# A change to a kernel

A Trainium2 kernel in raw Bass. Each change is traced through the code before it is run; then its result is given, and at the end why.

## The inputs

From the reference program:

~~~python
D_MODEL = 1024
BATCH = 1
SEQ = 256
DEPTH = 2
REL_BUCKETS = 32
REL_MAX_EXACT = 16
REL_MAX_DIST = 128
ATTN_HEADS = 8
GLA_HEADS = 4
GLA_DK = 64
GLA_DV = 128
GLA_RANK = 16
GLA_TAU = 16.0
GLA_CHUNK = 64
SWA_HEADS = ATTN_HEADS
SWA_KV_HEADS = 2
SWA_DH = 64
SWA_WINDOW = 128
MOBA_HEADS = ATTN_HEADS
MOBA_KV_HEADS = 2
MOBA_DH = 128
MOBA_BLOCK = 256
MOBA_TOPK = 3
MOBA_Q_CHUNK = 32
EPS = 1e-6
A_WIDTH = GLA_HEADS * GLA_DV
B_WIDTH = SWA_HEADS * SWA_DH
C_WIDTH = MOBA_HEADS * MOBA_DH
EVEN_WIDTH = A_WIDTH + B_WIDTH
EVEN_SPLITS = (GLA_HEADS * GLA_DK, GLA_HEADS * GLA_DK, A_WIDTH, GLA_RANK, A_WIDTH,
               B_WIDTH, SWA_KV_HEADS * SWA_DH, SWA_KV_HEADS * SWA_DH, B_WIDTH)
EVEN_COLS = 2832
ODD_SPLITS = (C_WIDTH, MOBA_KV_HEADS * MOBA_DH, MOBA_KV_HEADS * MOBA_DH, C_WIDTH)
ODD_COLS = 2560
N_EVEN = (DEPTH + 1) // 2
N_ODD = DEPTH // 2
PLE_DIM = 256
N_EVEN_2 = (DEPTH + 1) // 2
N_ODD_2 = DEPTH // 2
DA_HEADS = 4
DA_HEAD_DIM = 64
ROPE_THETA = 500000.0
def setup_inputs(seed=0):
    out = dict(first_inputs(seed))
    for name, value in second_inputs(seed + 1).items():
        if name != "x":
            out[name + "_2"] = value
    for name, value in third_inputs(seed + 2).items():
        if name != "x":
            out[name + "_3"] = value
    return out
def setup_inputs(seed=0):
    import zlib
    import numpy as np
    out = dict(_drawn_inputs(seed))
    spreads = {}
    factors = {'c_ln_b_2': 2.748,
     'attn_norm_g_3': 2.7,
     'mla_q_norm_g_3': 8.0,
     'mla_kv_norm_g_3': 8.0,
     'ffn_norm_g_3': 4.087,
     'final_norm_g_3': 2.979}
    for name, (base, spread) in spreads.items():
        noise = np.random.default_rng([zlib.crc32(name.encode()), seed]).standard_normal(out[name].shape)
        drawn = base * np.exp(spread * noise) if base else spread * noise
        out[name] = jnp.asarray(drawn.astype(out[name].dtype))
    for name, factor in factors.items():
        out[name] = (out[name] * factor).astype(out[name].dtype)
    return out
~~~

## The kernel

This version passes the check below. Parts that the changes do not touch are left out, as marked.

~~~python
import concourse.bass as bass
from concourse import mybir
F32 = mybir.dt.float32
F32R = mybir.dt.float32r
I32 = mybir.dt.int32
U32 = mybir.dt.uint32
ALU = mybir.AluOpType
ACT = mybir.ActivationFunctionType
AX_X = mybir.AxisListType.X
ENG = mybir.EngineType
ds = bass.ds
P = 128
D = 1024
KT = D // P
SEQ = 256
NT = SEQ // P
# ... lines 17 to 25 left out
NEXP = 8
TOPK3 = 64
NEG = -1.0e30
SLOTS = 128
# ... lines 30 to 44 left out
    for name, width in fields:
        table[name] = (at, width)
        at += width
    return table, at
# ... lines 49 to 55 stand in the diff
    ("final2", 8))
ROWS, N_ROWS = layout(("gla", P), ("subln", P), ("sinks", 8), ("lambda", 256), ("freq", 8))
WIDE_ROWS = ("final1", "lng", "lnb", "final2", "final3")
class Prog:
# ... lines 60 to 66 left out
        other.chunk, other.again = self.chunk, AHEAD + MOE_CHUNKS
        return other
    def tell(self, ins, sem):
        ins.then_inc(sem, 1)
        self.sent[sem.num] = self.sent.get(sem.num, 0) + 1
    def told(self, sem):
        return sem, self.sent[sem.num]
    def next(self, sem, by=1):
        self.passed[sem.num] = self.passed.get(sem.num, 0) + by
        return sem, self.passed[sem.num]
    def step(self, ins):
        self.tell(ins, self.own)
    def join(self):
        self.e.wait_ge(*self.told(self.own))
def last_layer(X):
    return 1 + NEXP + (NEXP if X.again else 0)
class Flow:
    def __init__(self, nc, name):
        def sem(what):
            return nc.alloc_semaphore(f"{name}_{what}")
        self.landed = [[sem(f"landed{k}_{half}") for half in range(2)] for k in range(RING)]
        self.high_made, self.split, self.used = sem("high_made"), sem("split"), sem("used")
        self.silu, self.acted, self.act_turned = sem("silu"), sem("acted"), sem("act_turned")
        self.act_high, self.act_low = sem("act_high"), sem("act_low")
        self.chosen, self.product, self.part_high, self.part_low = (
            sem("chosen"), sem("product_made"), sem("part_high"), sem("part_low"))
        self.weighted, self.w_turned, self.gates_made, self.spread_made, self.kept = (
# ... lines 94 to 108 stand in the diff
        def buf(name, shape, dtype=F32):
            return nc.alloc_sbuf_tensor(name, shape, dtype)
        self.ring = buf("ring", [P, RING, CHUNK])
        self.high = buf("high", [P, RING, CHUNK], F32R)
        self.low = buf("low", [P, RING, CHUNK], F32R)
# ... lines 114 to 121 left out
        self.mix = buf("mix", [P, NT, D])
        work_at = nc.sbuf_base
        self.work = buf("work", [P, WORK])
        self.spread = nc.alloc_sbuf_tensor_at("spread", [P, NEXP, SEQ], F32R, offset=work_at + 4 * SPREAD)
        self.logit = buf("logit", [P, 2, NT, KEYS3])
        self.probT = buf("probT", [P, 2, NT * NT, P])
        self.probM = buf("probM", [META, 2, NT, P])
        self.small = buf("small", [P, 256])
        self.both_gains = self.small[:, 224:240]
# ... lines 131 to 139 stand in the diff
        at, width = CONSTS[name]
        return self.consts[0:rows, at:at + width]
    def col(self, name, k):
# ... lines 143 to 157 left out
    def tokens(self, lo, width):
# ... lines 159 to 163 left out
def stream_part(k, flow, first, last, offset):
    sp, stream = k.nc.sync, k.a["stream"]
    def load(n, turn):
        for half in range(2):
            if type(turn) is not int or n >= RING:
                sp.wait_ge(flow.split, turn * (2 * RING) + (2 * (n - RING) + half + 1))
            cols = slice(half * HALF, (half + 1) * HALF)
            sp.dma_start(k.ring[:, n % RING, cols], stream[turn * RING + (n + offset), :, cols]).then_inc(
# ... lines 172 to 178 left out
        with k.nc.Fori(0, turns, engines=(ENG.SP,)) as r:
# ... lines 180 to 184 left out
def split_high(A, k, flow, c, i=0, halves=(0, 1)):
    slot = c % RING
    for half in halves:
# ... lines 188 to 191 left out
        A.e.copy(k.high[:, slot, cols], k.ring[:, slot, cols]).then_inc(flow.high_made, 1)
def split_low(V, k, flow, c, i=0, halves=(0, 1)):
    slot = c % RING
    for half in halves:
        cols = slice(half * HALF, (half + 1) * HALF)
        V.e.wait_ge(flow.high_made, i * (2 * RING) + (2 * c + half + 1))
        V.e.tensor_tensor(k.low[:, slot, cols], k.ring[:, slot, cols], k.high[:, slot, cols].bitcast(F32),
                          ALU.subtract).then_inc(flow.split, 1)
def wait_split(T, flow, c, i=0):
    T.e.wait_ge(flow.split, i * (2 * RING) + (2 * c + 2))
# ... lines 202 to 205 left out
    T.e.matmul(out, x[0], w[0], start=start, stop=False, **more)
    T.e.matmul(out, x[0], w[1], start=False, stop=False, **more)
    return T.e.matmul(out, x[1], w[0], start=False, stop=stop, **more)
def split_high_next(A, k, c, halves=(0, 1)):
    if c < k.n_chunks + A.again:
        split_high(A, k, k.main, c, 0, halves)
def split_low_next(V, k, c, halves=(0, 1)):
# ... lines 213 to 217 left out
def turn_pe(T, k, src, tiles, k_tiles, freed="parts_low", at=0):
# ... lines 219 to 223 left out
        for n, kt in enumerate(ks):
# ... lines 225 to 236 left out
def turn_act(A, k, tiles, k_tiles, high, gain=None, at=0, k0=0):
    width = sum(tiles)
    for b, ks in enumerate(turn_banks(tiles, k_tiles)):
        A.e.wait_ge(*A.next(k.s["turned"]))
        for n, kt in enumerate(ks):
# ... lines 242 to 245 left out
def turn_dve(V, k, tiles, k_tiles, dst, gain=None, at=0, k0=0):
    width = sum(tiles)
    high, low = dst
    for b, ks in enumerate(turn_banks(tiles, k_tiles)):
        V.e.wait_ge(*V.next(k.s["parts_high"]))
        for n, kt in enumerate(ks):
# ... lines 252 to 255 left out
def parts_made(T, k):
    T.e.wait_ge(k.s["parts_low"], T.passed[k.s["parts_low"].num])
def preload(A, k, func):
    A.e.activation(k.small[0:1, 218:219], k.small[0:1, 216:217], func)
def newton(V, k, out, var, scratch, done=None):
    V.e.wait_ge(*V.next(k.s["root"]))
# ... lines 262 to 284 left out
        kt = 2 * b + n
        ins = T.e.transpose(k.ps[:, 4 + b, (n * NT + t) * P:(n * NT + t + 1) * P], k.h[:, t, kt * P:(kt + 1) * P],
                            k.const("ident"))
    return ins
def turn_pair(T, k, b, turned="turned"):
    turn_columns(T, k, b, 0)
    T.tell(turn_columns(T, k, b, 1), k.s[turned])
def turn_first(T, k, turned="turned"):
    turn_pair(T, k, 0, turned)
    turn_pair(T, k, 1, turned)
def turn_last(T, k, t, turned="turned"):
    for b in (2, 3):
        ins = turn_columns(T, k, b, t)
# ... lines 298 to 300 left out
    turn_dve(V, k, TWO, 4, k.xT, gain, at=4)
def turn_last_dve(V, k, gain):
    turn_dve(V, k, TWO, 4, tuple(part[:, 4:8, :] for part in k.xT), gain, at=6, k0=4)
def first_products(T, k, sem, bank):
    c = T.chunk
    high, low = k.xT
    parts = k.s["parts_low"]
    def products(t, kts):
        for kt in kts:
# ... lines 310 to 336 left out
def first_pairs_pe(T, k, tiles):
    c = T.chunk
    high, low = k.xT
# ... lines 340 to 353 left out
        for kt in range(KT):
# ... lines 355 to 361 left out
        ins = A.e.activation(k.work[:, SCR + t * 512:SCR + (t + 1) * 512], k.h[:, t, cols], ACT.Square,
                             accum_out=squares_of(k, 0)[:, 2 * half + t:2 * half + t + 1])
    return ins
def root_act(A, k, out):
    A.e.wait_ge(*A.next(k.s["var_made"]))
    A.tell(A.e.activation(out, var_of(k), ACT.Sqrt), k.s["root"])
def roots_act(A, k, twice):
    if twice:
        A.e.wait_ge(*A.next(k.s["gained"]))
# ... lines 371 to 376 left out
def deferred_act(A, k, gain, sem, first, last, twice=False, start=False):
    turn_act(A, k, TWO, 4, k.xT[0], gain, at=4)
    if start:
        split_high(A, k, k.main, A.chunk)
    A.e.wait_ge(sem, A.passed.get(sem.num, 0) + first)
# ... lines 382 to 384 left out
    if start:
        A.e.wait_ge(k.s["x_last"], 16)
    else:
        A.e.wait_ge(*A.next(sem, last))
# ... lines 389 to 393 left out
def scaled(A, k):
    A.e.wait_ge(*A.next(k.s["scaled"]))
def mean_dve(V, k):
    ss, var = squares_of(k, 0), var_of(k)
    V.e.wait_ge(*V.next(k.s["squared"]))
    V.step(V.e.tensor_tensor(var, ss[:, 0:2], ss[:, 2:4], ALU.add))
    V.join()
    V.tell(V.e.tensor_scalar(var, var, 1.0 / D, 1e-6, ALU.mult, ALU.add), k.s["var_made"])
# ... lines 402 to 406 left out
def scale_twice_dve(V, k):
    gained, r1, r = gained_of(k), first_scale_of(k), scale_of(k)
    V.e.wait_ge(*V.next(k.s["final_loaded"], 16))
    for t in range(NT):
        ins = V.e.tensor_tensor(gained[:, t, :], k.h[:, t, :], k.wide[:, 0, :], ALU.mult)
# ... lines 412 to 415 left out
    V.e.wait_ge(*V.next(k.s["squared"]))
# ... lines 417 to 420 left out
    V.tell(V.e.tensor_scalar(var, var, 1.0 / D, 1e-6, ALU.mult, ALU.add), k.s["var_made"])
    newton(V, k, r, var, tmp)
    V.join()
    V.tell(V.e.tensor_tensor(r, r, r1, ALU.mult), k.s["scaled"])
    V.e.wait_ge(*V.told(k.s["gained"]))
    for t in range(NT):
        V.step(V.e.tensor_scalar(k.h[:, t, :], gained[:, t, :], r1[:, t:t + 1], None, ALU.mult))
def load_row_act(A, k, name):
    at = WIDE_ROWS.index(name)
    A.e.dma_start(k.wide[:, 0, :], k.a["wide_rows"][:, at * D:(at + 1) * D].to_broadcast([P, D])).then_inc(
# ... lines 431 to 433 left out
def meta_square_act(A, k):
    A.e.wait_ge(k.s["spatial_loaded"], 64)
    A.tell(A.e.activation(k.work[0:META, 6144 + D:6144 + 2 * D], meta_of(k), ACT.Square,
                          accum_out=k.small[0:META, 52:53]), k.s["squared"])
def meta_var_dve(V, k):
    V.e.wait_ge(*V.next(k.s["squared"]))
    V.tell(V.e.tensor_scalar(k.small[0:META, 53:54], k.small[0:META, 52:53], 1.0 / D, 1e-6, ALU.mult, ALU.add),
           k.s["var_made"])
def meta_root_act(A, k):
    A.e.wait_ge(*A.next(k.s["var_made"]))
# ... lines 444 to 448 left out
    V.tell(V.e.tensor_scalar(meta_of(k), meta_of(k), r, None, ALU.mult), k.s["normed"])
def meta_pe(T, k):
    T.e.wait_ge(*T.next(k.s["normed"]))
    for kt in range(KT):
        ins = T.e.transpose(k.ps[:, 7, kt * META:(kt + 1) * META], meta_of(k)[:, kt * P:(kt + 1) * P],
                            k.const("ident", META)[:, 0:META])
    T.tell(ins, k.s["meta_turned"])
def meta_parts_dve(V, k):
    scaled_rows = k.work[:, 6144 + D:6144 + D + KT * META].rearrange("p (k m) -> p k m", k=KT)
    high, low = (part[:, :, SEQ:KEYS3] for part in k.xT)
    V.e.wait_ge(*V.next(k.s["meta_turned"]))
# ... lines 460 to 464 left out
    V.tell(V.e.tensor_tensor(low, scaled_rows, high.bitcast(F32), ALU.subtract), k.s["meta_parts"])
def gated_pe(T, k, flow, x, c0, u, y, between):
    ps = k.ps
    high, low = (part[:, 0:512].rearrange("p (f s) -> p f s", f=2) for part in k.smallT)
    act = k.area(SWI, 2, NT, P)
    ident = k.const("ident")
    def up(f, c, i=0, turned=None):
        wait_split(T, flow, c, i)
        for kt in range(KT):
# ... lines 474 to 477 left out
    def turn(f, i):
        T.e.wait_ge(flow.acted, i * 2 + (22 * u + f + 1))
        ins = T.e.transpose(ps[:, 6 + f, 0:P], act[:, f, 0, :], ident)
# ... lines 481 to 483 left out
        for half in range(2):
# ... lines 485 to 487 left out
    def turn_round(i, start=False):
        turn(0, i)
        up(0, c0 + 2, i, 1)
        wait_split(T, flow, c0 + 3, i)
        down(0, c0 + 3, i, start)
        down(1, c0 + 3, i, start).then_inc(flow.used, 1)
        up(1, c0 + 4, i)
# ... lines 495 to 500 stand in the diff
    turn(0, FG - 1)
    turn(1, FG - 1)
    between(1)
# ... lines 504 to 506 left out
def gated_act(A, k, flow, c0, u, split, between):
    ps, n = k.ps, P
    silu = k.area(SWI + 512, 2, NT, P)
    high = k.smallT[0][:, 0:512].rearrange("p (f s) -> p f s", f=2)
    hidden = ps[:, 4:6, :].rearrange("p f (t m w) -> p f t m w", t=NT, m=2)
    def activate(f, c, i, more):
        A.e.wait_ge(flow.used, i * RING + (c + 1))
        if type(more) is not int or u:
            A.e.wait_ge(flow.acted, more * 2 + (22 * u + f - 1))
        A.e.activation(silu[:, f, 0, :], hidden[:, f, 0, 0, :], ACT.Silu).then_inc(flow.silu, 1)
    def parts(f, i):
        A.e.wait_ge(flow.act_turned, i * 2 + (22 * u + f + 1))
        A.e.copy(high[:, f, 0:n], ps[:, 6 + f, 0:n]).then_inc(flow.act_high, 1)
# ... lines 520 to 536 left out
def gated_dve(V, k, flow, c0, u, split, between):
    ps, n = k.ps, P
    act, silu = k.area(SWI, 2, NT, P), k.area(SWI + 512, 2, NT, P)
    high, low = (part[:, 0:512].rearrange("p (f s) -> p f s", f=2) for part in k.smallT)
# ... lines 541 to 545 left out
    def parts(f, i):
        V.e.wait_ge(flow.act_high, i * 2 + (22 * u + f + 1))
        V.e.tensor_tensor(low[:, f, 0:n], ps[:, 6 + f, 0:n], high[:, f, 0:n].bitcast(F32), ALU.subtract).then_inc(
            flow.act_low, 1)
    split(V, k, flow, c0 + AHEAD)
    activate(0, 0)
# ... lines 552 to 557 stand in the diff
        parts(1, i)
        activate(0, i + 1)
        split(V, k, flow, c0 + 3 + AHEAD, i)
        split(V, k, flow, c0 + 4 + AHEAD, i)
# ... lines 562 to 571 left out
def dense_pe(T, k, u):
    high, low = k.xT
    flow, c0 = k.main, T.chunk
    acts = hidden_of(k)[2]
    sem, parts = k.s["added"], k.s["parts_low"]
    def products(f, c, m, kts):
        for kt in kts:
# ... lines 579 to 582 left out
    def first():
        T.e.wait_ge(flow.split, 2 * c0 + 1)
        T.e.wait_ge(sem, T.passed[sem.num] - 1)
# ... lines 586 to 588 left out
        T.e.wait_ge(sem, T.passed[sem.num])
# ... lines 590 to 597 left out
    def up(f, c, i=0):
# ... lines 599 to 602 left out
    def sums(f, t, half, c, start=False, stop=False):
# ... lines 604 to 621 left out
        return sums(1, t, half, c, stop=True)
# ... lines 623 to 625 left out
    T.e.wait_ge(*T.next(k.s["diagonal"]))
    for t in range(NT):
        ins = T.e.matmul(k.ps[:, 6, t * P:(t + 1) * P], k.const("tril")[:, P - 1:P].to_broadcast([P, P]),
                         scale_rows(k)[1][:, t, :], start=True, stop=True)
# ... lines 630 to 640 left out
    T.e.wait_ge(*T.next(k.s["ffn_added"], 2))
# ... lines 642 to 647 left out
def skip_split(A, k, flow, c, i=0):
    if type(i) is not int or c < k.n_chunks + A.again:
        split_high(A, k, flow, c, i)
def skip_split_low(V, k, flow, c, i=0):
    if type(i) is not int or c < k.n_chunks + V.again:
        split_low(V, k, flow, c, i)
def dense_act(A, k, u):
    flow, c0 = k.main, A.chunk
    places, sums, (high, low) = hidden_of(k)
# ... lines 657 to 659 left out
    def parts(f, i):
        A.e.wait_ge(flow.acted, i * 2 + (22 * u + f + 1))
        A.e.wait_ge(flow.used, i * RING + (c0 + 1))
        A.e.copy(high[:, f, :], places[:, f, :]).then_inc(flow.act_high, 1)
# ... lines 664 to 680 left out
def dense_dve(V, k, u):
    flow, c0 = k.main, V.chunk
    places, sums, (high, low) = hidden_of(k)
    spread, diagonal = scale_rows(k)
    def scale(f, i, c):
        V.e.wait_ge(flow.used, i * RING + c + 1)
        V.e.tensor_tensor(places[:, f, :], sums[:, f, 0, :], spread, ALU.mult).then_inc(flow.act_turned, 1)
# ... lines 688 to 690 left out
    def parts(f, i):
        V.e.wait_ge(flow.act_high, i * 2 + (22 * u + f + 1))
        V.e.tensor_tensor(low[:, f, :], places[:, f, :], high[:, f, :].bitcast(F32), ALU.subtract).then_inc(
            flow.act_low, 1)
    V.e.wait_ge(*V.told(k.s["scaled"]))
    for t in range(NT):
        ins = V.e.tensor_scalar(diagonal[:, t, :], k.const("ident"), scale_of(k)[:, t:t + 1], None, ALU.mult)
# ... lines 698 to 775 left out
def jobs_act(A, k, jobs, banks, part):
    for n in part:
        turned = A.next(k.s["heads_turned"])
# ... lines 779 to 781 left out
def jobs_dve(V, k, jobs, banks, part):
    for n in part:
        turned = V.next(k.s["heads_turned"])
        if n % 2 == 0:
            V.e.wait_ge(*turned)
            V.tell(V.e.tensor_copy(*job_copy(k, banks, n, jobs[n])), k.s["heads_v"])
# ... lines 788 to 790 left out
class Steps:
# ... lines 792 to 808 left out
    def got(self, k, h):
        bank, at = self.outs[h % 2]
        return k.ps[:, bank, at:at + NT * self.dv]
def step_pe(T, k, a, s):
    ident = k.const("ident")
# ... lines 814 to 821 left out
    if h >= 0:
# ... lines 823 to 826 left out
        for t in range(NT):
            out = a.got(k, h)[:, t * a.dv:(t + 1) * a.dv]
            last = len(a.blocks) - NT + t
            for b in range(last + 1):
                if a.blocks[b][1] == P:
                    left, n = k.probT[:, h % 2, n, :], n + 1
                else:
                    left = k.probM[:, h % 2, t, :]
# ... lines 835 to 837 left out
    if 0 <= h < a.heads:
        bank, at = a.prob[h % 2]
# ... lines 840 to 861 left out
        ins = A.e.activation(L, L, ACT.Exp, bias=nmax[:, s, t:t + 1], accum_out=total[:, s, t:t + 1])
    if a.sink is not None:
        ins = A.e.activation(extra[:, s, :], nmax[:, s, :], ACT.Exp, bias=a.sink(s))
    A.tell(ins, k.s["soft"])
def spread_act(A, k, a, s):
# ... lines 867 to 869 left out
    bank, at = a.prob[h % 2]
# ... lines 871 to 873 left out
    ins = A.e.copy(k.probT[:, h % 2, 0:3, :].rearrange("p b w -> p (b w)"), k.ps[:, bank, at:at + 3 * P])
    if a.meta:
        ins = A.e.copy(k.probM[:, h % 2, :, :].rearrange("p b w -> p (b w)"), a.meta_rows(k))
# ... lines 877 to 890 left out
        ins = V.e.tensor_reduce(nmax[:, s, t:t + 1], a.logits_of(k, s, t), AX_X, ALU.max, negate=True)
# ... lines 892 to 896 left out
        ins = V.e.tensor_scalar(nmax[:, s, :], extra[:, s, :], -1.0, None, ALU.mult)
# ... lines 898 to 913 left out
    ins = V.e.tensor_tensor(a.out(h), got, total[:, h, :].unsqueeze(2).to_broadcast([P, NT, a.dv]), ALU.mult)
# ... lines 915 to 917 left out
        ins = V.e.tensor_tensor(a.out(h), a.out(h), a.gate(h), ALU.mult)
# ... lines 919 to 951 left out
        ins = T.e.matmul(k.ps[0:8, 6 + kind, 0:BIAS], k.small[0:33, 192:200], bucket[:, kind, 0:BIAS],
                         start=True, stop=True)
# ... lines 954 to 974 left out
def chunk_pe(T, k, m, tiles, after=None):
    c = T.chunk
    high, low = k.xT
# ... lines 978 to 984 left out
        for kt in range(KT):
# ... lines 986 to 992 left out
def evac_act(A, k, dst, m, func=None, at=None, r=None):
# ... lines 994 to 997 left out
        ins = A.e.activation(dst[:, :, at:at + CW], got, func or ACT.Copy)
# ... lines 999 to 1003 left out
def half_pe(T, k, n, part):
    c, t, bank = T.chunk, n % NT, n % 3
    high, low = k.xT
# ... lines 1007 to 1010 left out
    for kt in range(2 * part, 2 * part + 2):
        at = 4 * (n // 4) + kt
        x = tuple(half[:, at, t * P:(t + 1) * P] for half in k.xT)
        ins = times(T, k.ps[:, bank, :], x, weights(k, c, kt * 512, 512), kt == 0, kt == 3)
# ... lines 1015 to 1027 left out
    V.tell(V.e.tensor_tensor(k.h[:, t, cols], k.h[:, t, cols], k.ps[:, n % 3, :], ALU.add), k.s["added"])
def last_halves_pe(T, k, router=False):
    added = k.s["added"]
# ... lines 1031 to 1062 left out
    V.tell(V.e.tensor_scalar(ss, ss, 1.0 / P, 1e-6, ALU.mult, ALU.add), k.s["var_made"])
# ... lines 1064 to 1079 left out
        self.up, self.downT = k.work[0:16, 4608:4864], k.work[0:16, 4864:5120]
# ... lines 1081 to 1115 left out
    for kt in range(KT):
        w = tuple(part[:, kt, :] for part in g.down_parts)
        ins = times(T, k.ps[0:16, 2, 0:SEQ], w, (k.xT[0][:, kt, 0:SEQ], k.xT[1][:, kt, 0:SEQ]), kt == 0, kt == KT - 1)
# ... lines 1119 to 1122 left out
        ins = T.e.matmul(k.ps[:, 3, t * 256:(t + 1) * 256], g.downT[:, t * P:(t + 1) * P], g.up, start=True, stop=True)
# ... lines 1124 to 1208 left out
    turn_pe(T, k, k.mix_tile, TWO, 4, at=1)
# ... lines 1210 to 1230 left out
    evac_act(A, k, g.pr, 0, r=r)
# ... lines 1232 to 1238 left out
    A.step(A.e.activation(g.t1, g.t1, ACT.Exp, scale=-1.0))
    A.join()
    A.tell(A.e.activation(g.t1, g.t1, ACT.Ln, bias=1.0), s["logged"])
    evac_act(A, k, g.pr, 1, r=r)
# ... lines 1243 to 1245 left out
    evac_act(A, k, g.pr, 2, r=r)
# ... lines 1247 to 1249 left out
    A.e.activation(g.t2, g.b, ACT.Exp, scale=-1.0)
# ... lines 1251 to 1575 left out
def weight_dve(V, k):
    lam = k.row("lambda").rearrange("p (a b d) -> p a b d", a=2, b=2)
    prod = k.wide[:, 1, 0:128].rearrange("p (a d) -> p a d", a=2)
# ... lines 1579 to 1779 left out
def ple_gate_pe(T, k, m):
    c = T.chunk
    high, low = k.xT
# ... lines 1783 to 1816 left out
def ple_act(A, k, gain, twice=False):
# ... lines 1818 to 1843 left out
    added = A.passed.get(k.s["prod_out"].num, 0)
# ... lines 1845 to 1969 left out
def spatial_dve(V, k):
# ... lines 1971 to 1982 left out
    V.e.wait_ge(k.s["spatial_loaded"], 64)
    V.e.wait_ge(*V.told(k.s["centred"]))
# ... lines 1985 to 1987 left out
    V.e.wait_ge(*V.next(k.s["var_sq"]))
# ... lines 1989 to 2000 left out
    def groups(pair):
        V.e.wait_ge(*V.next(k.s["gated_mm"]))
# ... lines 2003 to 2030 left out
class Route:
    def __init__(self, k):
        at = [MOE]
        def area(*shape):
            v = k.area(at[0], *shape)
            at[0] += shape[0] * (shape[1] if len(shape) == 2 else 1)
            return v
        self.rw, self.lg, self.top = area(KT, 8), area(NT, 8), area(NT, 8)
        self.idx, self.idf = area(NT, 8).bitcast(U32), area(NT, 8)
        self.gates, self.place, self.place2, self.chosen = area(NT, 8), area(NT, 9), area(NT, 9), area(NT, 8)
        self.pick, self.most, self.ones = area(NT, 8), area(2), area(P)
        self.more = self.most[:, 1:2].bitcast(I32)
        self.xs = k.proj[:, 0:KT * SEQ].rearrange("p (k s) -> p k s", k=KT)
def router_operand_act(A, k, half):
    xs = Route(k).xs
    A.e.wait_ge(k.s["heads_turned"], A.next(k.s["heads_turned"], 2)[1] - 1)
# ... lines 2047 to 2051 left out
def router_operand_dve(V, k, half):
    xs = Route(k).xs
    V.e.wait_ge(*V.next(k.s["heads_turned"], 2))
# ... lines 2055 to 2059 left out
def route_pe(T, k):
# ... lines 2061 to 2067 left out
    T.e.wait_ge(s["added"], T.passed[s["added"].num] - 1)
    turn_last(T, k, 0, "heads_turned")
    T.e.wait_ge(*T.next(s["router_loaded"], 16))
    T.e.wait_ge(*T.next(s["xs_act"]))
    T.e.wait_ge(*T.next(s["xs_dve"]))
    scores(range(4))
    T.e.wait_ge(s["added"], T.passed[s["added"].num])
    turn_last(T, k, 1, "heads_turned")
    T.e.wait_ge(*T.next(s["xs_act"]))
    T.e.wait_ge(*T.next(s["xs_dve"]))
    T.tell(scores(range(4, 8)), s["route_made"])
    T.e.wait_ge(*T.next(s["chosen_made"]))
# ... lines 2080 to 2085 left out
    T.e.wait_ge(*T.next(s["normed"]))
def route_act(A, k):
    r, s = Route(k), k.s
    A.e.dma_start(r.rw, k.a["router_w_2"][0].rearrange("(k p) e -> p k e", p=P)).then_inc(s["router_loaded"], 16)
    router_operand_act(A, k, 0)
    A.e.wait_ge(s["added"], A.passed[s["added"].num] + 6)
# ... lines 2092 to 2094 left out
    A.e.wait_ge(*A.next(s["added"], 8))
    A.join()
    A.tell(square_act(A, k, 1), s["squared"])
    root_act(A, k, scale_of(k))
    preload(A, k, ACT.Exp)
    scaled(A, k)
    for t in range(NT):
        ins = A.e.activation(k.mix[:, t, :], k.h[:, t, :], ACT.Copy, scale=scale_of(k)[:, t:t + 1])
# ... lines 2103 to 2108 stand in the diff
    scale_h_dve(V, k)
    V.e.wait_ge(*V.next(s["route_made"]))
    V.step(V.e.tensor_copy(r.lg, ps[:, 3, 0:16].rearrange("p (t e) -> p t e", t=NT)))
# ... lines 2112 to 2133 left out
    V.e.wait_ge(*V.next(s["expd"]))
# ... lines 2135 to 2145 left out
    V.e.wait_ge(*V.next(s["counted"]))
# ... lines 2147 to 2149 left out
    V.step(V.e.tensor_scalar(r.more, r.most[:, 0:1], 0.5, None, ALU.is_gt))
    V.step(V.e.tensor_scalar(r.place, r.place, 1.0, None, ALU.subtract))
    V.join()
    V.tell(V.e.tensor_scalar(r.place2, r.place, float(SLOTS), None, ALU.subtract), s["routed"])
class Moe:
# ... lines 2155 to 2160 stand in the diff
    def out(self, e):
        return self.outs[:, e * D:(e + 1) * D]
    def rows(self, e):
        return self.out(e).rearrange("p (n w) -> p n w", n=KT)
def slot_tokens(k, u):
    return tuple(part[:, :, u * SLOTS:(u + 1) * SLOTS] for part in k.xT)
# ... lines 2167 to 2172 left out
def moe_pe(T, k, flow, c0, u0, read=None):
    m, ps, kept = Moe(k), k.ps, (NEXP - 1 if T.again else 0)
    def gather(bank, n):
        for kt in range(4 * n, 4 * n + 4):
            for t in range(NT):
                ins = T.e.matmul(ps[:, bank, (kt % 4) * P:(kt % 4 + 1) * P], k.mix[:, t, kt * P:(kt + 1) * P],
                                 m.sel[:, t, :], start=(t == 0), stop=(t == NT - 1))
        T.tell(ins, flow.product)
    def turn_weighted(n):
        T.e.wait_ge(*T.next(flow.weighted))
        if n:
            T.e.wait_ge(*T.next(flow.spread_made))
        for g in range(8):
# ... lines 2186 to 2194 stand in the diff
        more = read()
    for e in range(NEXP):
        u = e % 2
        T.e.wait_ge(*T.next(flow.part_low, 2))
        if e >= 2:
            T.e.wait_ge(flow.kept, kept + e - 1)
# ... lines 2201 to 2212 stand in the diff
    T.e.wait_ge(*T.next(flow.spread_made))
    for e in range(NEXP):
        T.e.wait_ge(*T.next(flow.part_low))
# ... lines 2216 to 2226 left out
def moe_act(A, k, flow, c0, u0, read=None):
    m, ps, more = Moe(k), k.ps, None
    def high(u, bank, n):
        A.e.wait_ge(*A.next(flow.product))
        for kt in range(4 * n, 4 * n + 4):
            ins = A.e.activation(slot_tokens(k, u)[0][:, kt, :], ps[:, bank, (kt % 4) * P:(kt % 4 + 1) * P], ACT.Copy,
                                 scale=k.col("ffn1", kt))
        A.tell(ins, flow.part_high)
    def gates(n):
        A.e.wait_ge(*A.next(flow.w_turned))
        for e in range(4):
            ins = A.e.activation(k.work[:, SCR + e * SEQ:SCR + (e + 1) * SEQ],
                                 ps[:, e // 2, e % 2 * SEQ:(e % 2 + 1) * SEQ], ACT.Copy,
                                 accum_out=m.gate[:, 4 * n + e:4 * n + e + 1])
        if n:
            A.join()
# ... lines 2243 to 2253 stand in the diff
            gates(n)
            if n == 0:
                A.e.wait_ge(*A.told(flow.gates_made))
                rows(0, m.rows(0))
        gated_act(A, k, flow, c0 + e * FFN_CHUNKS, u0 + e, split_high, between)
        if e < NEXP - 1:
            A.e.wait_ge(flow.used, c0 + (e + 1) * FFN_CHUNKS)
            A.tell(A.e.copy(m.out(e), ps[:, 2 * u:2 * u + 2, :].rearrange("p b w -> p (b w)")), flow.kept)
        if e == 0 and read is not None:
            A.e.wait_ge(*A.next(k.s["routed"]))
            more = read()
    A.e.wait_ge(flow.used, c0 + MOE_CHUNKS - 1)
    A.e.wait_ge(*A.told(flow.gates_made))
    for e in range(1, NEXP):
        if e >= 2:
            A.e.wait_ge(*A.next(flow.product))
        if e == NEXP - 1:
            A.e.wait_ge(flow.used, c0 + MOE_CHUNKS)
        rows(e, m.rows(e) if e < NEXP - 1 else out_sums(k, e))
# ... lines 2273 to 2279 stand in the diff
        V.tell(ins, flow.chosen)
    def weigh(n):
        for e in range(4 * n, 4 * n + 4):
            for t in range(NT):
                ins = V.e.tensor_scalar(m.weighted[:, e * NT + t, :], m.slots, place[:, t, e:e + 1],
                                        gates[:, t, e:e + 1], ALU.is_equal, ALU.mult)
        V.tell(ins, flow.weighted)
    def spread(n):
# ... lines 2288 to 2292 left out
    def low(u, bank, n):
        V.e.wait_ge(*V.next(flow.part_high))
        for kt in range(4 * n, 4 * n + 4):
            ins = V.e.scalar_tensor_tensor(slot_tokens(k, u)[1][:, kt, :], ps[:, bank, (kt % 4) * P:(kt % 4 + 1) * P],
                                           k.col("ffn1", kt), slot_tokens(k, u)[0][:, kt, :].bitcast(F32),
                                           ALU.mult, ALU.subtract)
        V.tell(ins, flow.part_low)
    def rows(e, src):
        high, low_part = out_parts(k, e)
# ... lines 2302 to 2317 stand in the diff
            if (e, n) == (NEXP - 2, 1):
                weigh(0)
            if (e, n) == (NEXP - 1, 0):
                weigh(1)
                rows(0, m.rows(0))
        gated_dve(V, k, flow, c0 + e * FFN_CHUNKS, u0 + e, split_low, between)
        if e == 0 and read is not None:
            V.e.wait_ge(*V.told(k.s["routed"]))
            more = read()
    for e in range(1, NEXP):
        rows(e, m.rows(e) if e < NEXP - 1 else out_sums(k, e))
    return more
def moe_add_dve(V, k, turn):
# ... lines 2331 to 2337 stand in the diff
    return k.nc.values_load(Route(k).more[0:1, 0:1], engines=(engine,), min_val=0, max_val=1)
def moe_again_pe(T, k):
    T.e.wait_ge(*T.next(k.main.moe_added, 4))
    ident = k.const("ident")
    T.e.transpose(k.ps[:, 4, 0:P], ident, ident).then_inc(k.main.used, AHEAD)
# ... lines 2343 to 2345 left out
def moe_again_act(A, k):
    A.e.wait_ge(*A.next(k.main.moe_added, 4))
# ... lines 2348 to 2361 left out
def after_experts_pe(T, k):
    T.e.wait_ge(*T.next(k.main.moe_added, 2))
# ... lines 2364 to 2378 left out
def block2_pe(T, k):
# ... lines 2380 to 2384 left out
    more = moe_pe(T, k, k.main, T.chunk, 1, lambda: overflow(k, ENG.PE))
    T.chunk += MOE_CHUNKS
    return more
def block2_act(A, k):
# ... lines 2389 to 2397 left out
    more = moe_act(A, k, k.main, A.chunk, 1, lambda: overflow(k, ENG.Activation))
    A.chunk += MOE_CHUNKS
    return more
def block2_dve(V, k):
# ... lines 2402 to 2416 left out
    more = moe_dve(V, k, k.main, V.chunk, 1, r.gates, r.place, lambda: overflow(k, ENG.DVE))
# ... lines 2418 to 2466 left out
JOB_BANKS, INDEX_BANKS, MLA_BANKS, DSA_BANKS = (3, 4, 5), (6, 7), (3, 4, 5), (3, 4)
# ... lines 2468 to 2515 left out
def choose_dve(V, k, b3, s):
# ... lines 2517 to 2521 left out
    if s < 8:
# ... lines 2523 to 2525 left out
        for t in range(NT):
            left = b3.left[:, at[t]:at[t] + b3.keys[t]]
# ... lines 2528 to 2594 left out
def block3_pe(T, k):
# ... lines 2596 to 2610 left out
    index = Jobs(T, k, b3.index_jobs, INDEX_BANKS)
# ... lines 2612 to 2671 left out
def block3_act(A, k):
# ... lines 2673 to 2711 left out
    A.e.wait_ge(*A.next(k.s["kr_turned"]))
# ... lines 2713 to 2760 left out
    A.e.wait_ge(*A.next(k.s["ffn_added"], 2))
    A.step(square_act(A, k, 0))
    preload(A, k, ACT.Sqrt)
    A.e.wait_ge(*A.next(k.s["ffn_added"], 2))
# ... lines 2765 to 2768 left out
    gained = gained_of(k)
# ... lines 2770 to 2772 left out
    A.e.dma_start(out[:, 1, :], k.h[:, 1, :]).then_inc(k.s["out_stored"], 16)
def block3_dve(V, k):
# ... lines 2775 to 2795 left out
    V.e.wait_ge(*V.next(k.s["ki_turned"]))
# ... lines 2797 to 2799 left out
    V.e.wait_ge(*V.next(k.s["small_out"], 8))
# ... lines 2801 to 2835 left out
    gained = gained_of(k)
    V.e.wait_ge(*V.next(k.s["final_loaded"], 16))
    for half in range(2):
        cols = slice(half * 512, (half + 1) * 512)
        for t in range(NT):
            dense_out_dve(V, k, t, half)
        V.e.wait_ge(*V.told(k.s["ffn_added"]))
        for t in range(NT):
            V.step(V.e.tensor_tensor(gained[:, t, cols], k.h[:, t, cols], k.wide[:, 0, cols], ALU.mult))
# ... lines 2845 to 2850 stand in the diff
    evac = N_IN1 + N_ODD + N_IN2 + N_OUT + N_CIN + N_OUT
    meta = b3.prm.unsqueeze(1)
    G.e.wait_ge(k.s["evac"], evac + 1)
    rope3(G, k, b3.pr[:, :, 160:224], 1, 32, 0, scratch)
# ... lines 2855 to 2873 left out
def tensor_program(k):
    T = Prog(k.nc.tensor, None)
    block1_pe(T, k)
    more = block2_pe(T, k)
# ... lines 2878 to 2885 left out
def scalar_program(k):
# ... lines 2887 to 2889 left out
    more = block2_act(A, k)
# ... lines 2891 to 2898 left out
def vector_program(k):
# ... lines 2900 to 2902 left out
    more = block2_dve(V, k)
# ... lines 2904 to 2908 left out
        moe_again_dve(over, k)
        after_experts_dve(over, k)
        block3_dve(over, k)
# ... lines 2912 to 2917 stand in the diff
    sp, part = k.nc.sync, k.moe_at + MOE_CHUNKS + AHEAD
    set_up_sync(k)
    stream_part(k, k.main, 0, part, 0)
    sp.wait_ge(k.s["routed"], 1)
    more = overflow(k, ENG.SP)
# ... lines 2923 to 2928 left out
def store_rows_sync(k):
    k.nc.sync.wait_ge(k.s["final_done"], 1)
# ... lines 2931 to 2939 left out
def shape_constants():
    import math
    import numpy as np
    i = np.arange(P)
    k = np.zeros((P, N_CONST), np.float32)
    def put(name, value):
# ... lines 2946 to 2951 stand in the diff
    put("half", i[:, None] // 64 == np.arange(2)[None, :])
    put("tril", i[:, None] <= i[None, :])
    q = i[:, None, None] + P * np.arange(NT)[None, :, None]
    seen = np.where(np.arange(SEQ)[None, None, :] <= q, 0.0, NEG)
    put("causal", np.concatenate([seen[:, 0, 0:P], seen[:, 1, :]], axis=1))
# ... lines 2957 to 2978 left out
def weight_stream(w):
# ... lines 2980 to 3010 left out
    def mixed(a):
        return np.concatenate([a[:, 0:1536], a[:, 2048:3072], a[:, 1536:2048]], axis=1)
    def third(a, ukv, uq):
        first = np.concatenate([a[:, 256:416], a[:, 2464:2536], np.zeros((D, 24), a.dtype), a[:, 0:256]], axis=1)
# ... lines 3015 to 3033 left out
def small_arrays(w):
    import numpy as np
    cols = np.zeros((P, N_COLS), np.float32)
    def put(name, a, width):
        at = COLS[name][0]
        cols[:, at:at + width] = a.reshape(width, P).T
# ... lines 3040 to 3081 left out
~~~

## The check

Each version is built for the chip and then run in the instruction-level simulator with its race detector on. The run must end, and the outputs must be finite and agree with the reference within bounds. A version can fail by a data race, a semaphore race, a deadlock, NaN or inf, wrong values, a read of memory that it has not written, or a refusal by the build. The simulator fills memory that was never written with NaN and refuses most reads of bytes that still belong to an earlier tile.

## Change 1, to the kernel above

~~~diff
--- before.py
+++ after.py
@@ -49,7 +49,7 @@
 CONSTS, N_CONST = layout(
     ("ident", P), ("tri", P), ("same", P), ("half", 2), ("tril", P), ("causal", P + SEQ),
     ("causal3", P + META + KEYS3), ("cos16", 48), ("sin16", 48), ("cos32", 96), ("sin32", 96), ("experts", NEXP),
-    ("upto", P), ("slots", SLOTS))
+    ("upto", P), ("slots", SLOTS), ("tokens", NT))
 COLS, N_COLS = layout(
     ("norm0", 8), ("norm1", 8), ("mix0", 8), ("mix1", 8), ("ffn0", 8), ("ffn1", 8), ("ple0", 8), ("ple1", 8),
     ("attn3", 8), ("ffn3", 8), ("q3", 2), ("kv3", 1), ("conv", 12), ("bs", 8), ("final1", 8),
@@ -94,15 +94,16 @@
             sem("weighted"), sem("weighted_turned"), sem("gates_made"), sem("spread_made"), sem("expert_kept"))
         self.moe_added = sem("moe_added")
 SIGNALS = (
-    "added angled angles_made bias_loaded bias_made centred chosen_made cleared conv_high conv_low conv_made "
-    "conv_z copied counted diagonal diff down_high down_loaded down_made down_ready down_split ends evac expd "
-    "exped exps ffn_added ffn_made final_done final_loaded gained gated gated_mm gla_done gla_made gla_scored "
-    "half_made heads_a heads_turned heads_v idx_added idx_made index_roped kd_made ke_made kept ki_copied "
-    "ki_turned kr_copied kr_turned kv_added left line_stored logged masked masked_l meta_parts meta_turned mixed "
-    "mla_roped normed ones_set out_stored outed p_loaded params parts_high parts_low plain pool_roped "
-    "probs_turned prod prod_out qk_roped reduced relu_made root route_made routed router_loaded rows_stored0 "
-    "rows_stored1 scale_spread scaled scored small_made small_out soft spatial_done spatial_loaded spread squared "
-    "states summed topped turned var_made var_sq weighed wsn_ready x_first x_last xs_act xs_dve z_made z_scaled").split()
+    "added all_chosen angled angles_made bias_loaded bias_made centred chosen_made cleared conv_high conv_low "
+    "conv_made conv_z copied counted diagonal diff down_high down_loaded down_made down_ready down_split ends "
+    "evac expd exped exps ffn_added ffn_made final_done final_loaded gained gated gated_mm gla_done gla_made "
+    "gla_scored half_made heads_a heads_turned heads_v idx_added idx_made index_roped indices_made kd_made "
+    "ke_made kept ki_copied ki_turned kr_copied kr_turned kv_added left line_stored logged masked masked_l "
+    "meta_parts meta_turned mixed mla_roped normed ones_set out_stored outed p_loaded params parts_high parts_low "
+    "plain pool_roped probs_turned prod prod_out qk_roped reduced relu_made root route_made routed router_loaded "
+    "rows_stored0 rows_stored1 scale_spread scaled scored small_made small_out soft spatial_done spatial_loaded "
+    "spread squared states summed tokens_stored topped turned var_made var_sq weighed wsn_ready x_first x_last "
+    "xs_act xs_dve z_made z_scaled").split()
 class Kernel:
     def __init__(self, nc, args, out):
         self.nc, self.a, self.out = nc, args, out
@@ -131,9 +132,11 @@
         self.ps = nc.alloc_psum_tensor("ps", [P, 8, 512], F32)
         self.bias_line = nc.dram_tensor("bias_line", [2, 8 * BIAS], F32).ap()
         self.bias_rows = nc.dram_tensor("bias_rows", [P, 2 * 8 * BIAS], F32).ap()
+        self.token_rows = nc.dram_tensor("token_rows", [SEQ, D], F32).ap()
         self.n_chunks = args["stream"].shape[0]
         self.moe_at = N_IN1 + 2 * N_OUT + N_ODD + N_IN2 + FFN_CHUNKS + 3 * N_OUT + 1 + N_CIN
         self.main = Flow(nc, "chunk")
+        self.rows_gathered = [nc.alloc_semaphore(f"rows_gathered{u}") for u in range(2)]
         self.s = {name: nc.alloc_semaphore(name) for name in SIGNALS}
         self.steps = {x: nc.alloc_semaphore(f"{x}_steps") for x in ("act", "dve", "pool")}
     def const(self, name, rows=P):
@@ -495,6 +498,7 @@
     up(0, c0)
     between(0)
     up(1, c0 + 1)
+    between(2)
     turn_round(0, True)
     with k.nc.Fori(1, FG - 1, engines=(ENG.PE,)) as i:
         turn_round(i)
@@ -552,6 +556,7 @@
     between(0)
     split(V, k, flow, c0 + 1 + AHEAD)
     activate(1, 0)
+    between(2)
     with k.nc.Fori(0, FG - 1, engines=(ENG.DVE,)) as i:
         parts(0, i)
         split(V, k, flow, c0 + 2 + AHEAD, i)
@@ -2103,6 +2108,8 @@
     A.tell(ins, s["normed"])
     A.e.wait_ge(*A.next(s["diff"]))
     A.tell(A.e.activation(k.small[:, 212:214], k.small[:, 210:212], ACT.Exp), s["expd"])
+    A.e.wait_ge(*A.told(s["expd"]))
+    A.e.dma_start(k.token_rows.rearrange("(t p) d -> p t d", p=P), k.mix[:, :, :]).then_inc(s["tokens_stored"], 16)
 def route_dve(V, k):
     r, ps, s, sm = Route(k), k.ps, k.s, k.small
     experts = k.const("experts")
@@ -2155,6 +2162,8 @@
     def __init__(self, k):
         self.sel, self.spread = k.area(1024, NT, P), k.spread
         self.weighted = k.area(4096, NEXP * NT, P)
+        self.chosen = self.weighted
+        self.index = k.small[:, 192:200].bitcast(U32)
         self.gate = k.small[:, 56:64]
         self.outs = k.proj[:, 0:NEXP * D]
         self.slots = k.const("slots")
@@ -2186,9 +2195,29 @@
             ins = T.e.transpose(ps[:, g // 4, (g % 4) * P:(g % 4 + 1) * P], m.weighted[:, 8 * n + g, :],
                                 k.const("ident"))
         T.tell(ins, flow.w_turned)
-    T.e.wait_ge(*T.next(flow.chosen))
-    gather(2, 0)
-    gather(3, 1)
+    def indices(first):
+        T.e.wait_ge(*T.next(k.s["all_chosen"]))
+        for e in range(first, NEXP):
+            for t in range(NT):
+                ins = T.e.matmul(ps[:, 3, e:e + 1], m.chosen[:, e * NT + t, :], k.const("tokens")[:, t:t + 1],
+                                 start=(t == 0), stop=(t == NT - 1))
+        T.tell(ins, flow.product)
+    def turn_rows(e, bank, n):
+        if n == 0:
+            sem = k.rows_gathered[e % 2]
+            T.e.wait_ge(*T.next(sem, 16))
+        for kt in range(4 * n, 4 * n + 4):
+            ins = T.e.transpose(ps[:, bank, (kt % 4) * P:(kt % 4 + 1) * P], k.mix[:, e % 2, kt * P:(kt + 1) * P],
+                                k.const("ident"))
+        T.tell(ins, flow.product)
+    if T.again:
+        indices(0)
+        turn_rows(0, 2, 0)
+        turn_rows(0, 3, 1)
+    else:
+        T.e.wait_ge(*T.next(flow.chosen))
+        gather(2, 0)
+        gather(3, 1)
     more = None
     if read is not None:
         T.e.wait_ge(*T.next(k.s["routed"]))
@@ -2201,12 +2230,17 @@
         def between(n):
             if n == 0 and e:
                 T.e.wait_ge(flow.kept, kept + e)
-            if e == NEXP - 1:
+            late = e == 0 and not T.again
+            if n == 2:
+                if late:
+                    indices(1)
+            elif e == NEXP - 1:
                 turn_weighted(n)
-                return
-            if n == 0:
-                T.e.wait_ge(*T.next(flow.chosen))
-            gather(2 - 2 * u + n, n)
+            elif not late:
+                turn_rows(e + 1, 2 - 2 * u + n, n)
+            elif n == 1:
+                turn_rows(e + 1, 2, 0)
+                turn_rows(e + 1, 3, 1)
         x = slot_tokens(k, u)
         gated_pe(T, k, flow, lambda kt: (x[0][:, kt, :], x[1][:, kt, :]), c0 + e * FFN_CHUNKS, u0 + e,
                  lambda half: ps[:, 2 * u + half, :], between).then_inc(flow.used, 1)
@@ -2243,11 +2277,19 @@
         A.tell(ins, flow.gates_made)
     def rows(e, src):
         A.tell(A.e.activation(out_parts(k, e)[0], src, ACT.Copy, scale=m.gate[:, e:e + 1]), flow.part_high)
+    if A.again:
+        A.next(flow.product)
     high(0, 2, 0)
     high(0, 3, 1)
     for e in range(NEXP):
         u = e % 2
         def between(n):
+            if e == 0 and not A.again:
+                if n == 1:
+                    A.next(flow.product)
+                    high(1, 2, 0)
+                    high(1, 3, 1)
+                return
             if e < NEXP - 1:
                 high(1 - u, 2 - 2 * u + n, n)
                 return
@@ -2273,7 +2315,7 @@
     return more
 def moe_dve(V, k, flow, c0, u0, gates, place, read=None):
     m, ps, more = Moe(k), k.ps, None
-    product = 3 * NEXP + 2 if V.again else 0
+    product = 3 * NEXP + 3 if V.again else 0
     def choose(e):
         for t in range(NT):
             ins = V.e.tensor_scalar(m.sel[:, t, :], m.slots, place[:, t, e:e + 1], None, ALU.is_equal)
@@ -2302,16 +2344,28 @@
         V.e.wait_ge(*V.next(flow.part_high))
         V.tell(V.e.scalar_tensor_tensor(low_part, src, m.gate[:, e:e + 1], high.bitcast(F32), ALU.mult, ALU.subtract),
                flow.part_low)
-    choose(0)
+    def indices(count, first):
+        V.e.wait_ge(flow.product, product + count)
+        V.tell(V.e.tensor_copy(m.index[:, first:NEXP], ps[:, 3, first:NEXP]), k.s["indices_made"])
+    if V.again:
+        indices(1, 0)
+    else:
+        choose(0)
     low(0, 2, 0)
     low(0, 3, 1)
     for e in range(NEXP):
         u = e % 2
-        if e < NEXP - 1:
-            V.e.wait_ge(flow.product, product + 2 * (e + 1))
-            choose(e + 1)
         def between(n):
-            if e < NEXP - 1:
+            late = e == 0 and not V.again
+            if n == 2:
+                if late:
+                    indices(3, 1)
+                return
+            if late:
+                if n == 1:
+                    low(1, 2, 0)
+                    low(1, 3, 1)
+            elif e < NEXP - 1:
                 low(1 - u, 2 - 2 * u + n, n)
             else:
                 spread(n)
@@ -2331,7 +2385,7 @@
     for half in range(2):
         cols = slice(half * 512, (half + 1) * 512)
         for t in range(NT):
-            V.e.wait_ge(k.main.product, turn * (3 * NEXP + 2) + 3 * NEXP - 2 + 2 * half + t + 1)
+            V.e.wait_ge(k.main.product, turn * (3 * NEXP + 3) + 3 * NEXP - 1 + 2 * half + t + 1)
             V.tell(V.e.tensor_tensor(k.h[:, t, cols], k.h[:, t, cols], token_sums(k, half, t), ALU.add),
                    k.main.moe_added)
 def overflow(k, engine):
@@ -2845,6 +2899,28 @@
     r = scale_h_dve(V, k)
     V.e.wait_ge(*V.told(k.s["scaled"]))
     V.tell(V.e.tensor_scalar(k.h[:, 0, :], gained[:, 0, :], r[:, 0:1], None, ALU.mult), k.s["final_done"])
+def gathers_pool(G, k, turn):
+    m, flow, r = Moe(k), k.main, Route(k)
+    place, first = (r.place, r.place2)[turn], 1 - turn
+    for e in range(first, NEXP):
+        for t in range(NT):
+            ins = G.e.tensor_scalar(m.chosen[:, e * NT + t, :], m.slots, place[:, t, e:e + 1], None, ALU.is_equal)
+    G.tell(ins, k.s["all_chosen"])
+    G.e.wait_ge(k.s["tokens_stored"], 16)
+    G.e.wait_ge(*G.next(k.s["indices_made"]))
+    for e in range(first, NEXP):
+        if e >= first + 2:
+            G.e.wait_ge(flow.product, turn * (3 * NEXP + 3) + 3 + 2 * (e - 2))
+        G.e.indirect_dma_start(k.mix[:, e % 2, :], None, k.token_rows,
+                               bass.IndirectOffsetOnAxis(ap=m.index[:, e:e + 1], axis=0)).then_inc(
+                                   k.rows_gathered[e % 2], 16)
+def experts_pool(G, k):
+    G.e.wait_ge(*G.next(k.s["routed"]))
+    more = overflow(k, ENG.Pool)
+    gathers_pool(G, k, 0)
+    with k.nc.If(more > 0):
+        G.e.wait_ge(k.main.moe_added, 4)
+        gathers_pool(G, k, 1)
 def block3_pool(G, k):
     b3 = Third(k)
     scratch = k.proj[:, 6368:6880]
@@ -2912,6 +2988,7 @@
 def gpsimd_program(k):
     G = Prog(k.nc.gpsimd, k.steps["pool"])
     angles_pool(G, k)
+    experts_pool(G, k)
     block3_pool(G, k)
     G.e.wait_ge(k.s["out_stored"], 32)
 def sync_program(k):
@@ -2946,6 +3023,7 @@
         at, width = CONSTS[name]
         k[:, at:at + width] = value.reshape(P, width)
     put("ident", np.eye(P))
+    put("tokens", i[:, None] + P * np.arange(NT)[None, :])
     same = i[:, None] // 64 == i[None, :] // 64
     put("tri", same & (i[:, None] <= i[None, :]))
     put("same", same)
~~~

### Trace

1. Hunks in order.
- CONSTS gains "tokens" (2 columns).
- SIGNALS gains all_chosen, indices_made, tokens_stored.
- Kernel gains DRAM token_rows [256,1024] and two rows_gathered semaphores.
- gated_pe and gated_dve call between(2) before their loops.
- route_act waits for expd, then stores k.mix to token_rows.
- Moe gains chosen (same bytes as weighted) and index (small 192:200 as U32).
- moe_pe gains indices (bank 3) and turn_rows (two banks), and uses the sel gather only for expert 0 of the first turn.
- moe_act gains A.next and a late branch.
- moe_dve loses choose(e+1) with its product wait, and gains indices. The product total goes from 26 to 27.
- Pool gains gathers_pool and experts_pool.
- shape_constants fills "tokens".

2. Store of the rows. ACT writes `k.mix[:, t, :]`, tells normed, runs the Exp that tells expd, waits for it, then issues the DMA. The Trainium skill's TensorE page gives ACT a strict FIFO, so the later Exp's completion covers both mix writes. Row `(t p)` is t*128+p. "tokens" holds p+128t, shape [128,2], which `reshape(P, width)` accepts. The numbering agrees.

3. Does a gather overwrite mix while the store or the expert-0 matmuls read it? Pool waits `tokens_stored` 16, the full DMA count. It then waits for indices_made 1, told by DVE after product 3. PE told product at 1 and 2 for the gather of expert 0 and at 3 for indices(1), and matmuls complete in program order. Both readers are finished before mix[:,1] is written.

4. Index values. The stationary operand is chosen [128 tokens,128 slots] and the moving one [128,1], giving ps[slot,3,e]. t=0 starts and t=1 stops, group after group, so a later start that clears the bank's bits meets no open group. The sum is one integer up to 255, or 0 for an empty slot. The fp32 to U32 copy is exact. An empty slot fetches row 0, which is finite. Its weighted row is all zero, so gate is 0 and the result vanishes as before.

5. Operands. Pool's tensor_scalar has SBUF operands only: slots, a [P,1] place column, and chosen. DVE, not Pool, reads PSUM. The index write goes to SBUF at 4 bytes. The indirect DMA is on Pool, the engine that the DMA page names for it. token_rows has 256 rows and every index is at most 255.

6. Product counts, first turn: gather 2, indices 3, turn_rows(j) ends at 3+2j, so j=1 gives 5 and j=7 gives 17. Then six products for experts 2..7 give 23 and four token sums give 27. The add waits 24-1+2*half+t+1: 24, 25, 26, 27. Second turn, base 27: indices 28, turn_rows(0) 30, turn_rows(7) 44, end 54. 27+24 up to 27+27 match. ACT: high(0) takes 1, 2; A.next skips 3; high(1) takes 4, 5. In the second turn A.next comes first and skips the indices. The lines that bring A.passed from 23 to 27 between turns are left out; the old code needed the same relative step of 4 (22 to 26).

7. Ring of two mix slots. First turn, first=1: e=1 into slot 1, e=2 into slot 0, no wait. e=3 waits 3+2*1=5, the end of turn_rows(1). e=7 waits 13, the end of turn_rows(5). Second turn: e=2 waits 27+3=30, e=7 waits 40, turn_rows(5)'s end. Each is the correct reader.

8. Do two DMAs share a rows_gathered semaphore in flight? e=1 and e=3 use rows_gathered[1]; e=3 is issued after product 5, and PE had already waited for 16 before making it. Values run 16, 32, 48, 64 on one and 16, 32, 48 on the other, one at a time. The second turn adds to both after moe_added 4. T.passed continues if the unseen lines of Prog's copy carry it, as every other counter needs.

9. Bank 3 in the first turn. indices(1) writes it in between(2). PE has already waited `T.next(flow.part_low, 2)`, and low follows high, so both readers of the expert-0 columns are done. DVE copies columns 1..7 while PE goes on in banks 0, 1 and 4 to 7. turn_rows(1,3,1) rewrites bank 3 only after rows_gathered[1], which follows indices_made. No collision is possible.

10. Banks at the first trips. Expert 0 accumulates in 0,1, with expert 1's rows in 2,3. Expert 1 accumulates in 2,3 after part_low, with expert 2's rows in 0,1 after `flow.kept, kept + e`. That is the old pattern. In the second turn indices(0) follows moe_added 4, so the earlier sums have been read.

11. chosen over weighted, work 4096:6144. The Pool writes come after routed. Could they hit live bytes of the gated work? weigh(0) and weigh(1) already write this region during experts 6 and 7 while act, silu, place and gates are in use, so those are disjoint. The reverse: weigh(0) overwrites chosen after DVE has passed product 3, hence after PE's reads. In the second turn Pool writes after moe_added 4, which follows every turn_weighted read. The constants SCR, SPREAD and MOE are left out, but spread is written at expert 7, later than chosen's last reader, and gates are among those found disjoint above.

12. Removed DVE waits. `product + 2*(e+1)` guarded rewriting sel; sel is now written once. low(1-u) writes a slot that expert e-1's matmuls read; it waits part_high, ACT waited product, and PE made that product after those matmuls. The order remains.

13. Is there a cycle? Pool waits routed, told by DVE with no need of Pool beyond angles_pool, which stands before this wait. PE's indices(1) wait all_chosen. DVE reaches between(2) after activate(1,0), which needs nothing of PE after up(1, c0+1), placed before between(2) on PE. Pool then gathers; PE waits rows_gathered at between(1). ACT and DVE wait for products 4 and 5 at the point where they waited for the gathers before. In the second turn PE needs Pool, Pool needs moe_added 4 (already told), and DVE needs PE. The chain ends.

14. between(2) at other experts: PE tests n == 2 first and does nothing, DVE returns, and ACT never gets it. Turn_weighted(2) cannot occur.

15. small 192:200: the printed earlier use is the bias matmul's 33 rows, in the bias preparation. The printed columns 52:64, 210:214, 216, 218 and 224:240 do not meet it. Other uses lie in omitted lines. The semaphores grow by 5 to 109 signals plus the flow's, below the 256 on the core, of which some are reserved. SBUF grows by 8 bytes a partition.

16. Pool's If: block3_pool follows in both cases, and its evac wait is an absolute count that the new code does not touch. The delay only makes Pool later.

17. No fault is found. The riskiest access is the indirect DMA into k.mix at e%2, closed by `G.e.wait_ge(flow.product, turn * (3 * NEXP + 3) + 3 + 2 * (e - 2))` and by the indices_made wait. What remains is unseen use of small 192:200 and of the work region. The forecast is a pass.

Verdict before the run: it passes the check (chance of passing: 80 in 100).

### Result

The version passed the check.

## Why change 1 passed

A near version failed with a data race:

~~~text
RaceCondition: Single-core race (core 0)
WRITE(mix) without proper synchronization with prior op WRITE(mix) that updates rows_gathered0 to 64, but this WRITE only waited on rows_gathered0 >= 48. Both are SDMA packets (numbered per (queue, engine) ring, over the whole run, in the order their producers registered them): prior is packets on SWDGE queue 0 (qPoolDynamic) engines 0,1,2,3,4,5,6,7,8,9,10,11,12,13,14,15 (#7 on engine 0); current is packets on SWDGE queue 0 (qPoolDynamic) engines 0,1,2,3,4,5,6,7,8,9,10,11,12,13,14,15 (#9 on engine 0): same ring (engine 0), but no packet from #7 up to (not including) #9 carries DMB or WB, and a [cut]
[cut]
~~~

From that version to this one:

~~~diff
--- before.py
+++ after.py
@@ -2910,5 +2910,5 @@
     G.e.wait_ge(*G.next(k.s["indices_made"]))
     for e in range(first, NEXP):
-        if e >= 3 - first:
+        if e >= first + 2:
             G.e.wait_ge(flow.product, turn * (3 * NEXP + 3) + 3 + 2 * (e - 2))
         G.e.indirect_dma_start(k.mix[:, e % 2, :], None, k.token_rows,
~~~

The easiest place to break is the two-slot ring in `k.mix`: from the third gather of a turn on, each gather overwrites the rows of the expert two before it. The guard is `if e >= first + 2:`, followed by a wait on `flow.product`.

With turn 1, `first` is 0. Gather 0 fills slot 0 and gather 2 refills it. Gather 2 waits for product 27 + 3 + 0 = 30, the end of `turn_rows(0)`. That routine itself waited for gather 0's 16 increments, so both the earlier write and its readers are finished.

The near version had `if e >= 3 - first:`. On turn 0 this gives e >= 2, one harmless extra wait for 3. On turn 1 it gives e >= 3, so gather 2 is issued with no product wait. The message fits. Gathers 2, 4 and 6 of turn 0 bring rows_gathered0 to 48, and gather 0 of turn 1 brings it to 64. The write that races with it had waited only for 48. On engine 0 the two are #7 and #9, two gathers apart, so it is gather 2.

The deciding rule is in the Trainium skill's DMA page: two DMAs on one queue or engine are not ordered, and only the full completion count shows that the data has landed. The message reports the same for one ring. On turn 0, `first` is 1, so gathers 1 and 2 use fresh slots, ordered by tokens_stored and indices_made.

The trace in hindsight. The forecast was right. Step 7 decided it: it ran both turns and gave e=2 of the second turn its wait for 30, exactly the wait that the near version lacked. Step 8 has the right counts, 64 and 48, which the near message confirms for rows_gathered0.

Step 15 is false in "The semaphores grow by 5 to 109 signals": SIGNALS grows by 3, from 106 to 109; the other two are `rows_gathered`, outside that list. Step 13 is false in placing both waits "at the point where they waited for the gathers before": ACT and DVE used to take the first half of expert 1 in between(0), and now take both halves in between(1). Its conclusion about the chain is not affected.

Steps 6, 8, 11 and 15 rested partly on left-out lines: A.passed between turns, Prog's copy, the work offsets, and other uses of small 192:200. The pass settles these doubts for the simulator. The near message shows that the second turn was reached there. Behaviour on a chip: not run.

To carry over. When a ring of DMA destinations is refilled from a variable first index, work out for each starting value which iteration first reuses a slot, and check that its wait covers the readers of that slot's previous gather.
